# A change to a kernel

A Trainium2 kernel in Tile. Each change is traced through the code before it is run; then its result is given, and at the end why.

## The inputs

From the reference program:

~~~python
D_MODEL = 2048
BATCH = 1
SEQ = 256
DEPTH = 1
MIX_WIDTH = D_MODEL
SSM_WIDTH = MIX_WIDTH // 2
SSM_GROUP = 16
SSM_GROUPS = SSM_WIDTH // SSM_GROUP
SSM_STATE = 64
DT_MIN = 1e-3
DT_MAX = 1e-1
QK_NOPE_DIM = 128
QK_ROPE_DIM = 64
V_HEAD_DIM = 128
MLA_WIDTH = MIX_WIDTH - SSM_WIDTH
MLA_HEADS = MLA_WIDTH // V_HEAD_DIM
Q_LORA_RANK = D_MODEL // 4
KV_LORA_RANK = D_MODEL // 8
ROPE_THETA = 10000.0
Q_BLOCK = 128
IN_WIDTH = SSM_WIDTH + Q_LORA_RANK + KV_LORA_RANK + QK_ROPE_DIM
D_FF = ((8 * D_MODEL // 3 + 255) // 256) * 256
CONV_WIDTH = 3
RMS_EPS = 1e-6
_first_inputs = first_inputs
_narrow_inputs = first_inputs
CHUNK = 64
HEAD_DIM = 64
D_SSD = D_MODEL
D_RWKV = D_MODEL
D_MIX = D_SSD + D_RWKV
SSD_HEADS = D_SSD // HEAD_DIM
SSD_GROUPS = 4
SSD_HPG = SSD_HEADS // SSD_GROUPS
SSD_STATE = 128
CONV_WIDTH_2 = 4
D_XBC = D_SSD + 2 * SSD_GROUPS * SSD_STATE
RWKV_HEADS = D_RWKV // HEAD_DIM
DECAY_LORA = 96
AAA_LORA = 96
GATE_LORA = 256
GATED_NORM_EPS = 1e-5
def setup_inputs(seed=0):
    out = dict(first_inputs(seed))
    for name, value in second_inputs(seed + 1).items():
        if name != "x":
            out[name + "_2"] = value
    return out
def setup_inputs(seed=0):
    import zlib
    import numpy as np
    out = dict(_drawn_inputs(seed))
    spreads = {}
    factors = {}
    for name, (base, spread) in spreads.items():
        noise = np.random.default_rng([zlib.crc32(name.encode()), seed]).standard_normal(out[name].shape)
        drawn = base * np.exp(spread * noise) if base else spread * noise
        out[name] = __import__('jax').numpy.asarray(drawn.astype(out[name].dtype))
    for name, factor in factors.items():
        out[name] = (out[name] * factor).astype(out[name].dtype)
    return out
~~~

## The kernel

This version passes the check below. Parts that the changes do not touch are left out, as marked.

~~~python
import math
from contextlib import ExitStack
import numpy as np
import concourse.bass as bass
import concourse.tile as tile
from concourse import mybir
from concourse._compat import with_exitstack
F32 = mybir.dt.float32
F32R = mybir.dt.float32r
I32 = mybir.dt.int32
AF = mybir.ActivationFunctionType
ALU = mybir.AluOpType
AX = mybir.AxisListType
PSUM = bass.MemoryType.PSUM
P = 128
T = 256
# ... lines 17 to 33 left out
def pack_w(w, k0=0, kn=None):
    kt = w.shape[0] // P
    kn = kt if kn is None else kn
# ... lines 37 to 46 left out
VEC1 = [
# ... lines 48 to 53 left out
    ("w0", 16), ("a0", 16), ("k_k", 16), ("k_a", 16), ("r_k", 16), ("gn_w", 16), ("gn_b", 16),
    ("norm2_g", 16), ("norm_f_g", 16),
]
VOFF = {}
# ... lines 58 to 62 left out
def pack(inp):
# ... lines 64 to 95 left out
    vec.update({
# ... lines 97 to 102 left out
        "k_a": f["rwkv_k_a_2"][0], "r_k": f["rwkv_r_k_2"][0], "gn_w": f["rwkv_gn_w_2"][0],
# ... lines 104 to 122 left out
    g["vec"] = np.ascontiguousarray(np.concatenate([col(vec[n]) for n, _ in VEC1], axis=1))
# ... lines 124 to 130 left out
        np.stack([lam(f["ssm_lambda_re"][0]), lam(f["ssm_lambda_im"][0]), lam(ldt)], axis=1))
    def bl(a):
        return np.moveaxis(gp(a), 4, 1).reshape(P, 32, 16)
    g["ssm_b"] = np.ascontiguousarray(np.stack([bl(f["ssm_b_re"][0]), bl(f["ssm_b_im"][0])], axis=1))
    cr = bl(f["ssm_c_re"][0].transpose(0, 2, 1))
    ci = bl(f["ssm_c_im"][0].transpose(0, 2, 1))
    g["ssm_c"] = np.ascontiguousarray(np.stack([cr, ci], axis=1))
    cz = np.zeros((P, 2, 32, 2, 16), np.float32)
    for i, c in enumerate((cr, ci)):
        cz[:64, i, :, 0] = c[:64]
        cz[64:, i, :, 1] = c[64:]
    g["ssm_cz"] = cz.reshape(P, 2, 32, 32)
    i = np.arange(P)
    ident = np.eye(P, dtype=np.float32)
    rot = np.zeros((P, P), np.float32)
    for m in range(P):
        r = m % 64
        if r < 32:
            rot[m + 32, m] = -1.0
        else:
            rot[m - 32, m] = 1.0
    mask = np.where(i[None, :] <= i[:, None], 0.0, -1e30).astype(np.float32)
    g["cst"] = np.ascontiguousarray(np.concatenate(
        [ident, rot, mask, np.zeros((P, P), np.float32), mask], axis=1))
    i64 = np.arange(64)
    incl = np.tile((i64[:, None] <= i64[None, :]).astype(np.float32), (2, 1))
    strict = np.tile((i64[:, None] < i64[None, :]).astype(np.float32), (2, 1))
    cen = np.kron(np.eye(2), np.eye(64) - 1.0 / 64).astype(np.float32)
    blk = np.kron(np.eye(2), np.ones((64, 64))).astype(np.float32)
    rst = np.broadcast_to((np.arange(T) % 64 != 0).astype(np.float32), (P, T))
    g["cst3"] = np.ascontiguousarray((i[:, None] <= i[None, :]).astype(np.float32))
    g["cst2"] = np.ascontiguousarray(np.concatenate([incl, strict, cen, blk, rst], axis=1))
    return g
# ... lines 164 to 170 stand in the diff
        self.acc = k.t(tag=tag)
    def add(self, src, scale=1.0, on_act=True):
        k, nc = self.k, self.k.nc
        self.i += 1
        sq = self.acc if self.i == 1 else k.t(tag="sq")
        if on_act:
            nc.scalar.activation(sq, src, AF.Square, scale=scale)
        else:
            nc.vector.tensor_tensor(sq, src, src, op=ALU.mult)
        if 1 < self.i < self.n:
            nc.gpsimd.tensor_tensor(self.acc, self.acc, sq, op=ALU.add)
        if self.i == self.n:
            first = self.out is None
            self.out = k.ssq_start() if first else self.out
            for q in (self.acc, sq):
                for b in range(2):
                    c = self.c + b
                    k.mmc(self.out[:, c:c + 1], q[:, b * P:b * P + P], k.ones[:, 0:1],
                          first and b == 0 and q is self.acc, self.last and b == 1 and q is sq)
class K:
    def __init__(self, ctx, tc, A, dbg=None):
        self.tc, self.nc, self.A, self.ctx = tc, tc.nc, A, ctx
        self.dbg = dbg or {}
        E = ctx.enter_context
        self.cst = E(tc.tile_pool(name="cst", bufs=1))
        self.raw = E(tc.tile_pool(name="raw", bufs=4))
        self.wh = E(tc.tile_pool(name="wh", bufs=3))
        self.wl = E(tc.tile_pool(name="wl", bufs=3))
        self.tmp = E(tc.tile_pool(name="tmp", bufs=3))
        self.sm = E(tc.tile_pool(name="sm", bufs=2))
        self.big = E(tc.tile_pool(name="big", bufs=1))
        dr = E(tc.tile_pool(name="dr", bufs=1, space=bass.MemoryType.DRAM))
        self.nd = [dr.tile([32, 32, 32], F32, name=f"n_d{i}") for i in range(8)]
# ... lines 204 to 216 left out
        self.one = False
    def nm(self, s="t"):
        self._n += 1
        return f"{s}{self._n}"
    BUFS = {"lo256": 2, "ev256": 6, "sq256": 2, "ra256": 1, "rb256": 1, "as384": 2, "at384": 1, "ev32": 3, "th256": 2, "s2": 6, "xa256": 1, "xb256": 1, "xc256": 1, "xd256": 1, "xi256": 1,
            **{f"k{i}32": 1 for i in range(1, 10)}}
    def t(self, w=T, tag="t", dt=F32, p=P, bufs=None):
        bufs = bufs or self.BUFS.get(f"{tag}{w}")
        pool = self.tmp if tag in ("lo", "ev", "sq", "th") else self.ph
        return pool.tile([p, w], dt, name=self.nm(tag), tag=f"{tag}{w}", bufs=bufs)
    def s(self, w, tag="s", bufs=None):
        bufs = bufs or self.BUFS.get(f"{tag}{w}")
        pool = self.sm if tag in ("s", "hne", "hoe", "hnl", "hol") else self.ph
        return pool.tile([P, w], F32, name=self.nm(tag), tag=f"{tag}{w}", bufs=bufs or 2)
    def b(self, shape, tag, dt=F32):
        return self.big.tile([P] + list(shape), dt, name=self.nm(tag), tag=tag)
# ... lines 233 to 238 left out
    def ps(self, w=512, tag="pm"):
        b = self.pb[tag].pop(0)
        self.pb[tag].append(b)
        self.banks.remove(b)
        self.banks.append(b)
        return self.pp.tile([P, 512], F32, name=self.nm(tag), tag=f"b{b}")[:, :w]
# ... lines 245 to 247 left out
    def bg(self, n=1):
        for _ in range(n):
            for g in list(self.bgs):
                if next(g, None) is None:
                    self.bgs.remove(g)
    def spawn(self, f):
        self.fibs.append([f, 1])
        self.step(self.fibs[-1])
    def step(self, f):
        n = next(f[0], None)
        if n is None:
# ... lines 259 to 266 left out
    def drain(self, g):
        for _ in g:
# ... lines 269 to 271 left out
    def piece(self, ap, nb):
        nc = self.nc
        r = self.raw.tile([P, KP * P], F32, name=self.nm("raw"), tag="raw")[:, :nb * P]
        h = self.wh.tile([P, KP * P], F32R, name=self.nm("wh"), tag="wh")[:, :nb * P]
        l = self.wl.tile([P, KP * P], F32R, name=self.nm("wl"), tag="wl")[:, :nb * P]
        nc.sync.dma_start(r, ap)
        nc.scalar.activation(h, r, AF.Copy)
# ... lines 279 to 285 left out
    def rows(self, src, k):
        if k % 4 == 0:
            r = self.raw.tile([P, KP * P], F32, name=self.nm("raw"), tag="raw")
# ... lines 289 to 305 left out
    def gemm(self, wap, kt, xs, woff=0, pcs=None):
        p = self.ps(tag="acc")
        for i, (k0, kn) in enumerate([q[:2] for q in pcs] if pcs else ksplit(kt)):
            h, l = pcs[i][2] if pcs else self.piece(wap[:, (woff + k0) * P:(woff + k0 + kn) * P], kn)
            for k in range(kn):
                kk = k0 + k
                self.mm(p, h[:, k * P:k * P + P], l[:, k * P:k * P + P], xs(kk), kk == 0, kk == kt - 1)
                self.tick()
        return p
    def evac(self, p, out, mul=None, eng=None):
        nc = self.nc
        if self.one:
            if mul is None:
                nc.scalar.activation(out, p[:, :T], AF.Copy)
# ... lines 320 to 323 left out
        nc.scalar.activation(lo, p[:, :T], AF.Copy)
        if mul is None:
# ... lines 326 to 330 left out
    def add_h(self, p, n):
        nc = self.nc
        lo = self.t(tag="lo")
        nc.scalar.activation(lo, p[:, :T], AF.Copy)
        nc.vector.tensor_tensor(self.h(n), self.h(n), p[:, T:], op=ALU.add)
        nc.vector.tensor_tensor(self.h(n), self.h(n), lo, op=ALU.add)
    def split(self, dst, src, gain=None):
        nc = self.nc
        if gain is None:
            nc.scalar.activation(dst[:, 0], src, AF.Copy)
            nc.vector.tensor_tensor(dst[:, 1], src, dst[:, 0].bitcast(F32), op=ALU.subtract)
        else:
            i = nc.scalar.activation(dst[:, 0], src, AF.Copy, scale=gain)
            nc.vector.scalar_tensor_tensor(dst[:, 1], src, gain, dst[:, 0].bitcast(F32), ALU.mult, ALU.subtract)
            return i
    def ssq_start(self):
        return self.pn.tile([P, 512], F32, name=self.nm("pn"), tag="pn")
# ... lines 348 to 355 left out
    def bcast(self, r, out, post=None, p=None):
        nc = self.nc
        p = self.ps(T) if p is None else p
        for b in range(2):
            nc.tensor.matmul(p[:, b * P:b * P + P], r[:, b:b + 1].to_broadcast([P, P]), self.ident,
                             start=True, stop=True)
        if post is None:
            nc.scalar.activation(out, p, AF.Copy)
        else:
            nc.scalar.activation(out, p, AF.Copy, scale=post)
    def v(self, name, i=0):
        o, _ = VOFF[name]
        return self.vec[:, o + i:o + i + 1]
# ... lines 369 to 371 left out
    def setup(self):
# ... lines 373 to 380 left out
        nc.scalar.activation(c.tile([P, 1], F32, name="act"), self.mhalf[:, :1], AF.Copy)
        nc.scalar.dma_start(self.vec[:, :16], A["vec"][:, :16])
        self.ident = self.cstt[:, 0:P]
# ... lines 384 to 414 left out
        V = nc.vector
# ... lines 416 to 442 left out
    def ssm_pre(self):
# ... lines 444 to 459 left out
        V = nc.vector
# ... lines 461 to 465 left out
        V.tensor_tensor(x, lr, lr, op=ALU.mult)
        V.tensor_tensor(y, li, li, op=ALU.mult)
        V.tensor_tensor(den, x, y, op=ALU.add)
        V.reciprocal(den, den)
        x, y = self.s(32, "k8"), self.s(32, "k9")
        V.tensor_tensor(x, nr, lr, op=ALU.mult)
        V.tensor_tensor(y, ni, li, op=ALU.mult)
        V.tensor_tensor(x, x, y, op=ALU.add)
        V.tensor_tensor(PZ[:, 0, 3], x, den, op=ALU.mult)
        x, y = self.s(32, "k8"), self.s(32, "k9")
        V.tensor_tensor(x, ni, lr, op=ALU.mult)
        V.tensor_tensor(y, nr, li, op=ALU.mult)
        V.tensor_tensor(x, x, y, op=ALU.subtract)
        V.tensor_tensor(PZ[:, 1, 3], x, den, op=ALU.mult)
        G = nc.vector
# ... lines 481 to 487 left out
        for n in (1, 2, 4):
            x, y = [self.ph.tile([P, 32, 4], F32, name=self.nm("ak"), tag=t, bufs=1)[:, :, :n] for t in ("scx", "scy")]
# ... lines 490 to 493 left out
            x, y = [self.ph.tile([P, 32, 4], F32, name=self.nm("ak"), tag=t, bufs=1)[:, :, :n] for t in ("scx", "scy")]
# ... lines 495 to 518 left out
    def ssm_ef(self, eng, out, pw, m, q, hf, im):
        o = 8 * q + 4 * hf
        sl = slice(o, o + 4)
        def pb(i):
            return pw[:, i, :, sl].rearrange("p s j -> p j s").unsqueeze(3).to_broadcast([P, 4, 4, 16])
        def mb(i):
            return m[:, i, 4 * hf:4 * hf + 4].unsqueeze(2).to_broadcast([P, 4, 4, 16])
        tg = "ef" if eng is self.nc.vector else "eg"
        x = self.ph.tile([P, 4, 4, 16], F32, name=self.nm("ef"), tag=tg + "x", bufs=1)
        y = self.ph.tile([P, 4, 4, 16], F32, name=self.nm("ef"), tag=tg + "y", bufs=1)
# ... lines 529 to 534 left out
    def ssm_batch(self, b):
        nc = self.nc
        V, S = nc.vector, nc.scalar
        Z = self.ph.tile([P, 8, 64], F32, name=self.nm("Z"), tag="Z", bufs=4)
        self.Z.append(Z)
        for q in range(4):
            for s in range(4):
                src = self.u[32 * q:32 * q + 32, 2 * b:2 * b + 2].rearrange("p j (c s) -> p j s c", s=4)[:, :, s]
                dst = Z[32 * s:32 * s + 32, 2 * q:2 * q + 2]
                S.activation(dst, src, AF.Copy)
        sb = self.ph.tile([P, 2, 8, 16], F32, name=self.nm("sb"), tag="sb", bufs=1)
        nc.sync.dma_start(sb, self.A["ssm_b"][:, :, 8 * b:8 * b + 8])
        scz = self.ph.tile([P, 2, 8, 32], F32, name=self.nm("scz"), tag="scz", bufs=1)
        nc.sync.dma_start(scz, self.A["ssm_cz"][:, :, 8 * b:8 * b + 8])
        S.activation(scz[:, 1], scz[:, 1], AF.Copy, scale=-1.0)
        for hf in range(2):
            hs = slice(4 * hf, 4 * hf + 4)
            self.ssm_ef(V, self.Ez[:, 0, hs], self.PZ, sb, b, hf, (0, 1, ALU.subtract))
            self.ssm_ef(V, self.Ez[:, 1, hs], self.PZ, sb, b, hf, (1, 0, ALU.add))
        yield 1
        Ez = self.Ez.rearrange("p r j s g h -> p r j (s g h)")
        pk = self.ps(256, "sp")
# ... lines 557 to 560 left out
        S.activation(self.M0[:, :, 3], pk, AF.Copy)
        for s in range(3):
            S.activation(self.M0[32 * s:32 * s + 32, :, 2], pk[32 * s + 32:32 * s + 64], AF.Copy)
        S.activation(self.M0[0:64, :, 1], pk[64:128], AF.Copy)
        S.activation(self.M0[0:32, :, 0], pk[96:128], AF.Copy)
        ET = []
        for r in range(2):
            for hf in range(2):
                pt = self.ps(tag="sp")
                for i in range(4):
                    nc.tensor.transpose(pt[:, P * i:P * i + P], Ez[:, r, 4 * hf + i], self.ident)
                et = self.ET[:, 2 * r + hf]
                S.activation(et, pt, AF.Copy)
                ET.append(et)
        yield 1
        for r in range(2):
            pv = self.ps(tag="sp")
            for j in range(8):
                self.mmc(pv[:, 64 * j:64 * j + 64], ET[2 * r + j // 4][:, P * (j % 4):P * (j % 4) + P], Z[:, j], True, True)
            dst = self.X[:, r, 8 * b:8 * b + 8]
            S.activation(dst, pv.rearrange("p (j c) -> p j c", j=8), AF.Copy)
        py = self.ps(tag="sp")
# ... lines 583 to 585 left out
        V.tensor_tensor(Z, Z, D, op=ALU.mult)
        V.tensor_tensor(Z, Z, py.rearrange("p (j c) -> p j c", j=8), op=ALU.add)
        yield 1
    def ssm_f(self, i):
        b, hf = divmod(i, 2)
        f = self.Fz[i % 4]
        if hf == 0:
            self.scq = self.ph.tile([P, 2, 8, 16], F32, name=self.nm("scq"), tag="scq", bufs=1)
            self.nc.sync.dma_start(self.scq, self.A["ssm_c"][:, :, 8 * b:8 * b + 8])
            self.nc.scalar.activation(self.scq[:, 1], self.scq[:, 1], AF.Copy, scale=-1.0)
        self.ssm_ef(self.nc.gpsimd, f[:, 0], self.PA, self.scq, b, hf, (0, 1, ALU.add))
        self.ssm_ef(self.nc.gpsimd, f[:, 1], self.PA, self.scq, b, hf, (1, 0, ALU.subtract))
    def ssm_scan(self, b0, nb):
        V = self.nc.vector
# ... lines 600 to 602 left out
        def tmp(w):
            return [self.ph.tile([P, 256], F32, name=self.nm("sc"), tag=t, bufs=1)[:, :w] for t in ("scx", "scy")]
# ... lines 605 to 629 left out
    def ssm_y(self, b):
        nc = self.nc
        X, Z = self.X, self.Z[b]
        py = self.ps(tag="sp")
# ... lines 634 to 641 left out
        py = py.rearrange("p (j c) -> p j c", j=8)
        nc.vector.tensor_tensor(Z[:, :, 1:], Z[:, :, 1:], py[:, :, 1:], op=ALU.add)
    def ssm_g(self, b):
        nc = self.nc
        V, S = nc.vector, nc.scalar
        Z = self.Z[b]
        g = self.ph.tile([P, 8, 64], F32, name=self.nm("sg"), tag="sg", bufs=1)
        S.activation(g, Z, AF.Square)
        V.tensor_scalar(g, g, 0.044715, 1.0, ALU.mult, ALU.add)
        V.tensor_tensor(g, g, Z, op=ALU.mult)
        S.activation(g, g, AF.Tanh, scale=math.sqrt(2.0 / math.pi))
        V.scalar_tensor_tensor(g, g, 1.0, Z, ALU.add, ALU.mult)
        for q in range(4):
            for s in range(4):
                dst = self.u[32 * q:32 * q + 32, 2 * b:2 * b + 2].rearrange("p j (c s) -> p j s c", s=4)[:, :, s]
                sl = slice(32 * s, 32 * s + 32)
                S.activation(dst, g[sl, 2 * q:2 * q + 2], AF.Copy)
        for j in range(2 * b, 2 * b + 2):
            self.split(self.gl[:, j], self.u[:, j])
    def glu_tile(self, n):
# ... lines 662 to 665 left out
        nc.scalar.activation(s, s, AF.Tanh, scale=0.25, bias=self.bglu[:, n:n + 1])
# ... lines 667 to 680 left out
    def rope(self, x, outs):
        nc = self.nc
        p = self.ps(T)
# ... lines 684 to 687 left out
        for o, sl in outs:
            nc.vector.tensor_tensor(o, a[sl], b[sl], op=ALU.add)
# ... lines 690 to 701 left out
    def mla_proj(self):
        nc, A = self.nc, self.A
        self.kn = self.b([8, T], "xx0")
        self.qn = self.b([8, T], "xx1")
        for i in range(2):
            h, l = self.piece(A["w_ukv_k"][i], 8)
            for n in range(4):
                p = self.ps(tag="acc")
# ... lines 710 to 713 left out
            yield 1
        self.vv = self.b([2, 1024], "xx2")
        for i in range(2):
            h, l = self.piece(A["w_ukv_v"][i], 8)
            for b in range(2):
                p = self.ps(tag="acc")
# ... lines 720 to 726 left out
                nc.scalar.activation(self.vv[:, b, 512 * i:512 * i + 512], p, AF.Copy)
            yield 1
        self.qp = self.b([4, T], "xx3")
        for i in (4, 5, 0, 1, 2, 3):
            h, l = self.piece(A["w_uq"][i], 8)
            for n in range(2):
                p = self.ps(tag="acc")
# ... lines 734 to 743 left out
            yield 1
    def attn_p(self, h):
        nc = self.nc
        V, G = nc.vector, nc.gpsimd
        ps = self.ps(384)
        for b, (o, kl) in enumerate(((0, 128), (128, 256))):
            sl = slice(b * P, b * P + P)
            nc.tensor.matmul(ps[:, o:o + kl], self.qn[:, h, sl], self.kn[:, h, :kl], start=True, stop=False)
            nc.tensor.matmul(ps[:, o:o + kl], self.qp[:, h // 2, sl], self.kpe[h % 2][:, :kl],
                             start=False, stop=True)
        s = self.t(384, "as")
        V.scalar_tensor_tensor(s, ps, 192 ** -0.5, self.mask, ALU.mult, ALU.add)
# ... lines 756 to 765 left out
    def attn_o(self, h, s):
        nc = self.nc
        pt = self.ps(384, "sp")
        for i in range(3):
            nc.tensor.transpose(pt[:, P * i:P * i + P], s[:, P * i:P * i + P], self.ident)
        st = self.t(384, "at")
        nc.scalar.activation(st, pt, AF.Copy)
        po = self.ps(T, "sp")
        vh = self.vv[:, :, h * P:h * P + P]
        nc.tensor.matmul(po[:, :P], vh[:, 0], st[:, :P], start=True, stop=True)
        nc.tensor.matmul(po[:, P:], vh[:, 0], st[:, P:2 * P], start=True, stop=False)
        nc.tensor.matmul(po[:, P:], vh[:, 1], st[:, 2 * P:], start=False, stop=True)
        y = self.t(tag="ev")
        nc.scalar.activation(y, po, AF.Copy)
# ... lines 780 to 783 left out
    def xx_new(self):
        ts = [self.b([4, 2, T], f"xx{i}", F32R) for i in range(4)]
        return lambda k: ts[k // 4][:, k % 4]
    def block1_mix(self):
        nc, A = self.nc, self.A
        self.one = True
# ... lines 790 to 825 left out
        for i, n in enumerate((12, 13, 14, 8, 9, 10, 11)):
# ... lines 827 to 849 left out
        self.ym, ps = [], []
        for i in range(10):
# ... lines 852 to 858 left out
            if i > 5:
                ps += [self.attn_p(2 * i - 12), self.attn_p(2 * i - 11)]
            if i > 6 and i < 9:
                for h in (2 * i - 14, 2 * i - 13):
                    self.attn_o(h, ps[h])
        self.ym.append(self.b([4, 2, T], "B0", F32R))
        for h in range(4, 8):
            self.attn_o(h, ps[h])
        self.ys = [self.ssm.tile([P, 4, 2, T], F32R, name=self.nm("ys"), tag=t) for t in ("FA", "FB")]
# ... lines 868 to 894 left out
        self.one = False
# ... lines 896 to 899 left out
    def ffn1(self, xx, pst):
# ... lines 901 to 910 left out
        for half in range(2):
            a0, a1 = self.b([4, 2, T], "B0", F32R), self.b([4, 2, T], "B1", F32R)
            a2 = self.b([8, 2, T], "X", F32R)
            a3 = self.f.tile([P, 6, 2, T], F32R, name=self.nm("ac"), tag="ac")
# ... lines 915 to 917 left out
            for i in range(22):
                gv = []
                for j, (n, rr) in enumerate(((22 * half + i, r), (NF1 + 22 * half + i, rh))):
# ... lines 921 to 923 left out
                    y = self.f.tile([P, T], F32, name=self.nm("cv"), tag="cv", bufs=4)
                    b = self.v("ffn_conv_b", n) if j == 0 else cbh[:, n - NF1:n - NF1 + 1]
                    nc.scalar.activation(y, a, AF.Identity, scale=self.v("ffn_conv_w2", n), bias=b)
# ... lines 927 to 931 left out
                th = self.f.tile([P, T], F32, name=self.nm("th"), tag="th", bufs=2)
                nc.scalar.activation(th, gv[0], AF.Tanh, scale=0.5)
# ... lines 934 to 957 left out
    def block2_pre(self, p1):
# ... lines 959 to 980 left out
        o, _ = VOFF["conv2_w0"]
# ... lines 982 to 1002 left out
    def shift_mix(self, p, out, i, scaled=True):
        nc = self.nc
        a = self.rms(p, scaled)
        nc.scalar.activation(out, a, AF.Copy, scale=self.omm[:, i:i + 1])
        nc.vector.scalar_tensor_tensor(out[:, 1:], a[:, :T - 1], self.v("mu", i), out[:, 1:], ALU.mult, ALU.add)
    def conv_silu(self, p, out, i, scaled=True):
# ... lines 1009 to 1013 left out
        nc.scalar.activation(y, a, AF.Identity, scale=w(3), bias=w(4))
# ... lines 1015 to 1020 left out
    def ssd_dt(self, x):
        nc = self.nc
        V = nc.vector
# ... lines 1024 to 1032 left out
        V.tensor_tensor(s, s, e, op=ALU.mult)
        V.tensor_tensor(q, s, s, op=ALU.mult)
# ... lines 1035 to 1046 left out
        for b in range(2):
            sl = slice(b * P, b * P + P)
            V.tensor_tensor_scan(self.CS[:, sl], self.ones, da[:, sl], 0.0, ALU.mult, ALU.add)
# ... lines 1050 to 1054 left out
        hd = self.ident[:, 96:]
        p = self.ps(160, "pst")
        for i, src in enumerate((self.CS[:, :P], self.CS[:, P:], dt[:, :P], dt[:, P:], dd)):
            nc.tensor.matmul(p[:, 32 * i:32 * i + 32], src, hd, start=True, stop=True)
        tk = c.tile([P, 5, 32], F32, name="tk")
        nc.scalar.activation(tk, p.rearrange("p (i h) -> p i h", i=5), AF.Copy)
        self.CSS, self.DTS, self.DDS = tk[:, 0:2], tk[:, 2:4], tk[:, 4]
    def ssd_group(self, g, pb, pc):
# ... lines 1063 to 1067 left out
        p = self.ps(384, "pcs")
        nc.tensor.transpose(p[:, :P], B[:, :P], self.ident)
        for b in range(2):
            sl = slice(b * P, b * P + P)
            nc.tensor.matmul(p[:, P + b * P:2 * P + b * P], B[:, sl], C[:, sl], start=True, stop=True)
        nc.scalar.activation(self.BT[:, g], p[:, :P], AF.Copy)
# ... lines 1074 to 1076 left out
    def ssd_pair(self, j, px, pz):
        nc = self.nc
        V = nc.vector
        g = j // 4
        cb = self.sd.tile([P, 2, T], F32, name=self.nm("cb"), tag="cb", bufs=3)
# ... lines 1082 to 1085 left out
        nc.scalar.activation(th, pz[:, :T], AF.Tanh, scale=0.5)
        V.scalar_tensor_tensor(zh, th, 1.0, pz[:, :T], ALU.add, ALU.mult)
        yield 1
        pt = self.ps(T, "pt")
        for b in range(2):
            nc.tensor.transpose(pt[:, b * P:b * P + P], x[:, b * P:b * P + P], self.ident)
        p4 = pt.rearrange("p (c h q) -> p c h q", c=2, h=2)
        xd = self.sd.tile([P, 2, P], F32, name=self.nm("xd"), tag="xd", bufs=2)
# ... lines 1094 to 1100 left out
        for h in range(2):
            hs = slice(64 * h, 64 * h + 64)
            nc.scalar.activation(ecs[hs], cb[hs, h, P:], AF.Exp)
        d = self.sd.tile([P, 2, 2, P], F32, name=self.nm("sd"), tag="sd", bufs=2)
# ... lines 1105 to 1111 left out
        yield 1
        pst = self.ps(T, "pst")
        nc.tensor.matmul(pst[:, :P], self.BT[:, g], xe, start=True, stop=True)
        H = self.t(P, "sH", bufs=2)
        nc.scalar.activation(H, pst[:, :P], AF.Copy)
        yd = self.ps(T, "py")
        for b in range(2):
            for h in range(2):
                hs = slice(64 * h, 64 * h + 64)
                nc.tensor.matmul(yd[hs, P * b:P * b + P], xd[:, b, hs], d[:, h, b], start=True, stop=True)
        yield 1
# ... lines 1123 to 1126 left out
        y = self.sd.tile([P, T], F32, name=self.nm("yg"), tag="yg", bufs=5)
# ... lines 1128 to 1132 left out
        yield 1
        if j % 4 == 3:
            rb = self.t(tag="rb", bufs=1)
            self.bcast(self.rsqrt(self.pgs.out, 512, eps=1e-5), rb, p=self.pgs.out[:, T:])
            for i, y in enumerate(self.ygs):
                nc.gpsimd.tensor_tensor(y, y, rb, op=ALU.mult)
                nc.sync.dma_start(self.ysd[:, j - 3 + i], y)
            yield 1
    def ssd_phase(self, xx):
        nc, A = self.nc, self.A
        W = A["w_in2"]
        self.tri = self.sd.tile([P, P], F32, name="tri")
        nc.scalar.dma_start(self.tri, A["cst3"])
        p = self.gemm(W[0], 16, xx)
        x0 = self.t(tag="ev")
        xs = self.x16()
        self.shift_mix(p, x0, 48, False)
        self.rescale(xs, range(4))
        self.twd = self.m2.tile([P, T], F32, name="twd")
        nc.scalar.activation(self.twd, x0, AF.Tanh)
        self.ssd_dt(x0)
        self.tad = self.m2.tile([P, T], F32, name="tad")
        self.shift_mix(self.gemm(W[1], 16, xx), self.tad, 49, False)
        self.rescale(xs, range(4, 8))
        self.tgd = self.m2.tile([P, 2, T], F32, name="tgd")
        for i in range(2):
            x0 = self.t(tag="ev")
            self.shift_mix(self.gemm(W[2 + i], 16, xx), x0, 50 + i, False)
            self.rescale(xs, range(8 + 4 * i, 12 + 4 * i))
            nc.scalar.activation(x0, x0, AF.Tanh, scale=0.5)
            nc.vector.tensor_scalar(self.tgd[:, i], x0, 1.0, 0.5, ALU.add, ALU.mult)
        self.CC = self.b([8, T], "hh0")
        self.BT = self.b([4, P], "hh1")
        for g in range(4):
            pb = self.gemm(W[4 + g], 16, xx)
            pc = self.gemm(W[8 + g], 16, xx)
            self.ssd_group(g, pb, pc)
        for j in range(16):
            px = self.gemm(W[12 + j], 16, xs)
            pz = self.gemm(W[28 + j], 16, xs)
            for _ in self.ssd_pair(j, px, pz):
                pass
# ... lines 1175 to 1183 stand in the diff
        x = self.b([4, 4, 2, 64], "hh0")
        self.AR = [x[:, i] for i in range(4)] + [c.tile([P, 4, 2, 64], F32, name="AR4")]
        x = self.b([8, T], "hh1")
        self.Nc, self.L = sets(x[:, 0:4]), sets(x[:, 4:8])
        self.Gs = self.b([4, 2, 4, 64], "xx2")
        self.UV = self.b([4, 2, 4, 64], "xx3")
        nc.gpsimd.memset(self.L, 0.0)
        self.cen2 = c.tile([P, 64], F32, name="cen2")
        nc.gpsimd.tensor_tensor(self.cen2, self.cen[:, :64], self.cen[:, 64:], op=ALU.add)
        self.id2 = c.tile([P, 64], F32, name="id2")
        nc.gpsimd.tensor_tensor(self.id2, self.ident[:, :64], self.ident[:, 64:], op=ALU.add)
        self.D0 = c.tile([P, 8, 48], F32, name="D0")
        nc.gpsimd.memset(self.D0, 0.0)
        self.um = c.tile([P, 1], F32, name="um")
        nc.gpsimd.memset(self.um, 0.0)
        for b in range(4):
            nc.gpsimd.memset(self.D0[32 * b:32 * b + 32].rearrange("p a t -> p (a t)")[:, 16 + b % 2::50], 1.0)
            nc.gpsimd.memset(self.um[32 * b:32 * b + 16], 1.0)
        self.pcb = [self.ps(tag="pc") for _ in range(2)]
    def pair(self, out, lhsT, rhs, start=True, stop=True):
        for h in range(2):
            hs = slice(64 * h, 64 * h + 64)
            self.nc.tensor.matmul(out[hs], lhsT[hs], rhs[hs], start=start, stop=stop)
    def pair2(self, out, lhsT, rhs, start=True, stop=True):
        for h in range(2):
            self.nc.tensor.matmul(out[64 * h:64 * h + 64], lhsT(h), rhs(h), start=start, stop=stop)
    def rt(self, name, w=T, bufs=4):
        return self.rw.tile([P, w], F32, name=self.nm(name), tag=name, bufs=bufs)
    def rv(self, tag="rv", bufs=11):
        return self.rw.tile([P, T], F32, name=self.nm(tag), tag=tag, bufs=bufs)
    @staticmethod
    def c4(x):
        return x.rearrange("p (c t) -> p c t", c=4)
    def head_scale(self, p, sqs, tg, floor=None):
        nc = self.nc
        n = 4 * len(sqs)
        for i, sq in enumerate(sqs):
# ... lines 1221 to 1230 left out
        nc.scalar.activation(du.rearrange("p (b t) -> p b t", t=64), n3.unsqueeze(2).to_broadcast([P, n, 64]), AF.Copy)
        def spread(q):
            for b in range(n // 2):
                nc.tensor.transpose(q[:, b * P:b * P + P], du[:, b * P:b * P + P], self.ident)
            return q
        return spread
    def rwkv_k(self, st, pk):
        nc, A = self.nc, self.A
        V, G, S = nc.vector, nc.gpsimd, nc.scalar
        c4 = self.c4
        j = st["j"]
        k = st["k"] = self.rv("kvr", 8)
        self.shift_mix(pk, k, 16 + j)
        sq = self.t(tag="sq")
        S.activation(sq, k, AF.Square, scale=self.v("k_k", j))
        pw = self.ssq_start()
        lw = st["lw"]
        nc.tensor.matmul(pw[:, :T], lw[:, 0:P], self.twd, start=True, stop=True)
        nc.tensor.matmul(pw[:, T:], lw[:, P:], self.tad, start=True, stop=True)
        cx = self.rv()
        S.activation(cx, pw[:, :T], AF.Tanh, scale=0.5, bias=self.hw0[:, j:j + 1])
        V.tensor_scalar(cx, cx, 1.0, -0.5 * math.exp(-0.5), ALU.add, ALU.mult)
        a2 = self.rv()
        S.activation(a2, pw[:, T:], AF.Tanh, scale=0.5, bias=self.ha0[:, j:j + 1])
        Pt, Pi = st["Pt"], st["Pi"] = self.rv(), self.rv()
        V.tensor_tensor_scan(Pi, self.rst, cx, 0.0, ALU.mult, ALU.add)
        G.tensor_tensor(cx, Pi, cx, op=ALU.subtract)
        S.activation(cx, cx, AF.Exp)
        S.activation(Pt, Pi, AF.Exp)
        S.activation(Pi, Pi, AF.Exp, scale=-1.0)
        PC = st["PC"] = self.rt("PC", 4)
        G.tensor_scalar(PC, Pt[:, 63::64], 1.0, None, ALU.mult)
        yield TK[0]
        p = self.ssq_start()
        spread = self.head_scale(p, [sq], "e", floor=1e-24)
        yield TK[1]
        pn = spread(p[:, T:])
        kk = self.rv()
        V.scalar_tensor_tensor(kk, k, self.v("k_k", j), pn, ALU.mult, ALU.mult)
        V.scalar_tensor_tensor(st["AR"][:, :, 0], c4(kk), -1.0, c4(cx), ALU.mult, ALU.mult)
        V.scalar_tensor_tensor(kk, a2, 1.0, kk, ALU.add, ALU.mult)
        S.activation(a2, a2, AF.Identity, scale=self.hka[:, j:j + 1], bias=self.oka[:, j:j + 1])
# ... lines 1273 to 1282 stand in the diff
        self.shift_mix(pv, v, 32 + st["j"])
        yield TK[2][st["j"] % 2]
# ... lines 1285 to 1292 stand in the diff
        nc = self.nc
# ... lines 1294 to 1300 stand in the diff
        V.tensor_tensor(AR[:, :, 1], c4(r), c4(st["Pt"]), op=ALU.mult)
# ... lines 1302 to 1337 stand in the diff
        V.tensor_tensor(bon, pb, st["v"], op=ALU.mult)
    def rwkv_group(self, g):
        nc, A = self.nc, self.A
        V, G, S = nc.vector, nc.gpsimd, nc.scalar
        N = self.rw.tile([P, 16, 32], F32, name=self.nm("N"), tag="N", bufs=1)
        nf = self.nd[g].rearrange("k s t -> k (s t)")
        for b in range(4):
            u = 528 * (b // 2)
            nc.sync.dma_start(N[32 * b:32 * b + 32].rearrange("p s t -> p (s t)")[:, :496], nf[:, u:u + 496])
        D = self.rw.tile([P, 8, 48], F32, name=self.nm("D"), tag="D", bufs=1)
        S.activation(D, self.D0, AF.Copy)
        for s in range(15):
            m, na = 15 - s, s // 2 + 1
            t = self.rw.tile([P, 64], F32, name=self.nm("ti"), tag="ti", bufs=1)
            t = t[:, :na * m].rearrange("p (i t) -> p i t", i=na)
            V.tensor_tensor(t, D[:, 0:na, 16 + s:17 + s].to_broadcast([P, na, m]),
                            N[:, s:s + 1, s + 1:16].to_broadcast([P, na, m]), op=ALU.mult)
            V.tensor_tensor(D[:, 0:na, 17 + s:32], D[:, 0:na, 17 + s:32], t, op=ALU.add)
        for b in range(4):
            dst = self.nd2[g].rearrange("k (u a b) t -> u b k a t", u=2, b=2)[b // 2, b % 2]
            o = 16 - 16 * (b // 2)
            nc.sync.dma_start(dst, D[32 * b:32 * b + 32, :, o:o + 32])
        sl = slice(2 * (g % 2), 2 * (g % 2) + 2)
        Lg, Ng = self.L[:, sl], self.Nc[:, sl]
        lo = [slice(64 * h, 64 * h + 32) for h in range(2)]
        hi = [slice(64 * h + 32, 64 * h + 64) for h in range(2)]
        Ld = self.rw.tile([P, 2, 4, 32], F32, name=self.nm("Ld"), tag="Ld", bufs=1)
        for h in range(2):
            for sb, sr in enumerate((lo[h], hi[h])):
                for i in range(2):
                    o = 16 * i + 4 * (2 * h + sb)
                    nc.sync.dma_start(Ld[sr, i], self.nd2[g][o:o + 4].rearrange("c s t -> s c t"))
        yield TK[6]
        def zt(i):
            return self.rw.tile([P, 2, 4, 32], F32, name=self.nm("zt"), tag=f"zt{i}", bufs=1)
        def flipped():
            t = zt(0)
            V.transpose(t.rearrange("p i c t -> p (i c t)"), Ld.rearrange("p i c t -> p (i c t)"))
            return t
        t1, t2 = flipped(), zt(1)
        p = self.ps(tag="pz").rearrange("p (a i c t) -> p a i c t", a=2, i=2, c=4)
        ic = [(i, c, h) for i in range(2) for c in range(4) for h in range(2)]
        qs = [(i, c, sr, 32 * sb) for i, c, h in ic for sb, sr in enumerate((lo[h], hi[h]))]
        for i, c, sr, o in qs:
            nc.tensor.matmul(p[sr, 0, i, c], Ng[sr, i, c, o:o + 32], t1[sr, i, c], start=True, stop=True)
        S.activation(t2, p[:, 0], AF.Copy)
        yield TK[7]
        for i, c, sr, o in qs:
            nc.tensor.matmul(p[sr, 1, i, c], t2[sr, i, c], Ld[sr, i, c], start=True, stop=True)
        V.scalar_tensor_tensor(Ld[:, :, :, 16:], p[:, 1, :, :, 16:], self.um, Ld[:, :, :, 16:], ALU.mult, ALU.add)
        t1, t2 = flipped(), zt(1)
        for h in range(2):
            S.activation(Lg[lo[h], :, :, :32], Ld[lo[h]], AF.Copy)
            S.activation(Lg[hi[h], :, :, 32:], Ld[hi[h]], AF.Copy)
        yield TK[7]
        p = self.ps(tag="pz").rearrange("p (a i c t) -> p a i c t", a=2, i=2, c=4)
        for i, c, h in ic:
            nc.tensor.matmul(p[hi[h], 0, i, c], Ng[lo[h], i, c, 32:], t1[lo[h], i, c], start=True, stop=True)
        for h in range(2):
            S.activation(t2[hi[h]], p[hi[h], 0], AF.Copy)
        yield TK[7]
        for i, c, h in ic:
            nc.tensor.matmul(p[lo[h], 1, i, c], t2[hi[h], i, c], Ld[hi[h], i, c], start=True, stop=True)
        for h in range(2):
            S.activation(Lg[lo[h], :, :, 32:], p[lo[h], 1], AF.Copy)
        ts = [self.rs_.pop(2 * g + i) for i in range(2)]
        halves = [slice(64 * h, 64 * h + 64) for h in range(2)]
        WS = self.pcb[0][:, :P].rearrange("p (i n) -> p i n", i=2)
        py = self.pcb[1].rearrange("p (i c n) -> p i c n", i=2, c=4)
        UV = self.UV[:, sl]
        def sv(w=64, tag="sv", bufs=6):
            return self.rw.tile([P, w], F32, name=self.nm(tag), tag=tag, bufs=bufs)
        Sc = [None, None]
# ... lines 1411 to 1417 stand in the diff
                    Ct[i] = sv()
                    S.activation(Ct[i], Sc[i], AF.Copy, scale=t["PC"][:, c:c + 1])
            V.tensor_copy(ws, WS)
            yield TK[8][0]
            for i in range(2):
                self.pair(WS[:, i], Lg[:, i, c], ws[:, i])
            for h, hs in enumerate(halves):
                V.tensor_copy(UV[hs, :, h, c], WS[hs])
            yield TK[8][1]
            if c < 3:
                for i, t in enumerate(ts):
                    self.pair2(WS[:, i], lambda h: t["BK"][:, h, c], lambda h: t["UV"][:, h, c])
                Sn = [sv(), sv()]
                for i, t in enumerate(ts):
                    PC = t["PC"][:, c:c + 1]
                    if c:
                        V.scalar_tensor_tensor(Sn[i], WS[:, i], PC, Ct[i], ALU.mult, ALU.add)
                    else:
                        V.tensor_scalar(Sn[i], WS[:, i], PC, None, ALU.mult)
            for i, t in enumerate(ts):
                self.pair2(py[:, i, c], lambda h: t["UV"][:, h, c], lambda h: t["Gs"][:, h, c], not i and not c, False)
            if c:
                for i, t in enumerate(ts):
                    self.pair(py[:, i, c], Sc[i], t["AR"][:, c, 1], False, c == 3 and i == 1)
            Sc = Sn
            if c < 3:
                yield TK[8][2]
        ys, sq = [self.rt("yc", bufs=4) for _ in range(2)], self.rt("sqc", 512, bufs=1)
        for i in range(2):
            S.activation(ys[i], py[:, i], AF.Copy)
            S.activation(sq[:, T * i:T * i + T], ys[i], AF.Square)
        lw = self.rt("lw2", 512, 1)
        for i in range(2):
            nc.sync.dma_start(lw[:, 256 * i:256 * i + 256], A["lora"][2 * g + i][:, 256:])
        yield TK[9]
        spread = self.head_scale(self.pcb[1], [sq[:, :T], sq[:, T:]], "l")
        yield TK[10]
        pn = spread(self.ps())
        pg = self.ps()
        for i in range(2):
            for k in range(2):
                nc.tensor.matmul(pg[:, T * i:T * i + T], lw[:, 256 * i + P * k:256 * i + P * k + P], self.tgd[:, k],
                                 start=k == 0, stop=k == 1)
        for i, y in enumerate(ys):
            j = 2 * g + i
            V.scalar_tensor_tensor(y, y, self.v("gn_w", j), pn[:, T * i:T * i + T], ALU.mult, ALU.mult)
            V.scalar_tensor_tensor(y, y, self.v("gn_b", j), ts[i]["bon"], ALU.add, ALU.add)
            V.tensor_tensor(y, y, pg[:, T * i:T * i + T], op=ALU.mult)
            nc.sync.dma_start(self.yrd[:, j], y)
    def rwkv_phase(self, xx):
        nc, V = self.nc, self.nc.vector
        W = self.A["w_in2"]
        self.rwkv_alloc()
        self.rs_ = {}
        with self.tc.manual_schedule(engines={mybir.EngineType.PE}):
            def lora(j):
                t = self.t(tag="th")
                nc.sync.dma_start(t, self.A["lora"][j][:, 0:256])
# ... lines 1476 to 1482 stand in the diff
                if j < 15:
                    lw = lora(j + 1)
                self.spawn(self.rwkv_k(st, self.gemm(W[60 + j], 16, xx)))
                self.spawn(self.rwkv_v(st, self.gemm(W[76 + j], 16, xx)))
                self.spawn(self.rwkv_r(st, self.gemm(W[44 + j], 16, xx)))
            xs = self.x16()
            for k in range(16):
                t = self.rows(self.ysd, k)
                self.split(xs(k), t, self.v("ssd_norm_g", k))
            for n in range(16):
                h = self.t(tag="ev")
                nc.sync.dma_start(h, self.hd[:, n])
                V.scalar_tensor_tensor(h, h, self.v("final_norm_w", n), self.R1, ALU.mult, ALU.mult)
                V.tensor_tensor(h, h, self.gemm(self.A["w_out2"][n], 16, xs)[:, :T], op=ALU.add)
                nc.sync.dma_start(self.hd2[:, n], h)
            while self.fibs:
                self.tick()
    def h_load(self):
        nc = self.nc
        self.setup2()
        self.hh = [self.b([8, T], f"hh{i}") for i in range(2)]
        for i in range(2):
            nc.scalar.dma_start(self.hh[i], self.A["h2T"][:, 8 * i:8 * i + 8])
        xx = self.xx_new()
        cg = self.big.tile([P, 16], F32, name="cg")
        nc.vector.tensor_tensor(cg, self.vs("final_norm_w"), self.vs("norm1_g"), op=ALU.mult)
        with ExitStack() as es:
            self.ph = es.enter_context(self.tc.tile_pool(name="hl", bufs=1))
            q1 = Sums(self, 16, last=False)
            q2 = Sums(self, 16, 2, "qb", True)
            for n in range(16):
                self.split(xx(n), self.h(n), cg[:, n:n + 1])
                q1.add(self.h(n))
# ... lines 1516 to 1518 left out
    def block2(self, xx, p1, upto=99):
# ... lines 1520 to 1522 left out
        with ExitStack() as es0:
            self.m2 = es0.enter_context(self.tc.tile_pool(name="m2", bufs=1))
            with ExitStack() as es:
                self.psum(acc=2, pm=1, pt=1, pcs=1, py=1, pst=1)
# ... lines 1527 to 1533 left out
            with ExitStack() as es:
                self.rw = self.ph = es.enter_context(self.tc.tile_pool(name="rw", bufs=1))
# ... lines 1536 to 1556 left out
        V = nc.vector
# ... lines 1558 to 1572 left out
    def ffn2(self):
        nc, A = self.nc, self.A
        V, G = nc.vector, nc.gpsimd
# ... lines 1576 to 1579 left out
        for half in range(2):
            a1 = self.xx_new()
            a2 = self.f.tile([P, 6, 2, T], F32R, name=self.nm("ac"), tag="ac")
            def ac(k, a1=a1, a2=a2):
                return a1(k) if k < 16 else a2[:, k - 16]
            for i in range(22):
# ... lines 1586 to 1588 left out
                nc.scalar.activation(th, g, AF.Tanh, scale=0.5)
# ... lines 1590 to 1595 left out
            for n in range(16):
# ... lines 1597 to 1604 left out
                nc.scalar.activation(self.h(n), self.h(n), AF.Copy, scale=self.v("norm_f_g", n))
# ... lines 1606 to 1608 left out
        for i, m in enumerate((1, 1, 2, 2, 2, 2, 2, 2, 1, 1)):
            hs = self.hh[n // 8][:, n % 8:n % 8 + m]
            V.tensor_tensor(hs, hs, self.R1.unsqueeze(1).to_broadcast([P, m, T]), op=ALU.mult)
            (nc.scalar if i % 2 else nc.sync).dma_start(self.A["out"][:, n:n + m], hs)
# ... lines 1613 to 1650 left out
~~~

## The check

Each version is built for the chip and then run in the instruction-level simulator with its race detector on. The run must end, and the outputs must be finite and agree with the reference within bounds. A version can fail by a data race, a semaphore race, a deadlock, NaN or inf, wrong values, a read of memory that it has not written, or a refusal by the build. The simulator fills memory that was never written with NaN and refuses most reads of bytes that still belong to an earlier tile. Tile gives a tile its slot at its first write; tiles of one tag take their slots in the order in which the code first writes them, while other ready work may be reordered; a deadlock over slots is found when the kernel is built. The race detector takes semaphore waits and drains, with what follows from them, as order. Queue order serves between TensorE's matmuls and transposes, except in the row-tile case below; on another engine it does not order a compute instruction's write after an earlier compute instruction's read, whatever the distance. It also counts as data races, when nothing orders them, two engines on one PSUM bank and 32-partition quadrant, reads included; two matmuls from different row tiles of one tiling mode into one bank and quadrant; and two Pool instructions in which different Q7 cores both read or both write the same 16 partitions, the cores being counted from each operand's start partition. A wait on an engine's compute instruction covers its earlier compute instructions. Most reads of SBUF or PSUM bytes last written under another tensor's name are refused, padding included.

## Change 1, to the kernel above

~~~diff
--- before.py
+++ after.py
@@ -164,7 +164,7 @@
 X0 = [(0, 2, 0, 4), (2, 2, 4, 4), (4, 4, 8, 8), (8, 4, 0, 0), (12, 4, 0, 0)]
 PB = [0.0, 0.625, 1.0, 1.0, 0.625, 0.625]
 EV = [(1, 2), (1, 4, 5, 8), 4, 1]
-TK = [18, 17, (44, 19), (34, 12), 6, 10, 56, 7, (7, 7, 7), 14, 16]
+TK = [18, 17, (44, 19), (34, 12), 12, 14, 56, 7, (7, 7, 7), 14, 16]
 class Sums:
     def __init__(self, k, n, c=0, tag="qa", out=None, last=True):
         self.k, self.n, self.c, self.i, self.out, self.last = k, n, c, 0, out, last
@@ -1175,9 +1175,7 @@
         return xs
     def rwkv_alloc(self):
         nc, c = self.nc, self.rw
-        bk = self.b([8, T], "xx0").rearrange("p (s c) t -> p s (c t)", s=4).rearrange("p s (c t) -> p s c t", c=4)
-        nc.gpsimd.memset(bk, 0.0)
-        self.bz, self.kz = bk[:, 0:2], bk[:, 2:4]
+        self.z = self.b([4, 4, 2, 64], "xx0")
         def sets(x):
             return x.rearrange("p i (c t) -> p i c t", c=4)
         self.BK = self.b([8, T], "xx1").rearrange("p (i h) t -> p i h t", i=4).rearrange("p i h (c n) -> p i h c n", c=4)
@@ -1273,10 +1271,10 @@
         V.tensor_tensor(k, k, a2, op=ALU.mult)
         for h in range(2):
             hs = slice(64 * h, 64 * h + 64)
-            V.scalar_tensor_tensor(st["bz"][hs, :, hs], c4(kk)[hs], 0.5, c4(Pi)[hs], ALU.mult, ALU.mult)
+            V.scalar_tensor_tensor(st["z"][hs, :, h], c4(kk)[hs], 0.5, c4(Pi)[hs], ALU.mult, ALU.mult)
         for h in range(2):
             hs = slice(64 * h, 64 * h + 64)
-            V.tensor_tensor(st["kz"][hs, :, hs], c4(k)[hs], c4(Pi)[hs], op=ALU.mult)
+            V.tensor_tensor(st["z"][hs, :, 1 - h], c4(k)[hs], c4(Pi)[hs], op=ALU.mult)
     def rwkv_v(self, st, pv):
         nc = self.nc
         v = st["v"] = self.rv("kvr", 8)
@@ -1285,8 +1283,6 @@
         pt = self.ps(T).rearrange("p (c n) -> p c n", c=4)
         for c in range(4):
             self.pair(pt[:, c], self.c4(v)[:, c], self.cen2)
-        Vc = st["Vc"] = self.rw.tile([P, 4, 64], F32, name=self.nm("Vc"), tag="Vc", bufs=4)
-        nc.scalar.activation(Vc, pt, AF.Copy)
         for h in range(2):
             nc.scalar.activation(st["UV"][64 - 64 * h:128 - 64 * h, h], pt[64 * h:64 * h + 64], AF.Copy)
     def rwkv_r(self, st, pr):
@@ -1294,7 +1290,7 @@
         V, S = nc.vector, nc.scalar
         c4 = self.c4
         j = st["j"]
-        AR, Nc, Gs, BK, bz, kz = [st[x] for x in ("AR", "Nc", "Gs", "BK", "bz", "kz")]
+        AR, Nc, Gs, BK, z = [st[x] for x in ("AR", "Nc", "Gs", "BK", "z")]
         halves = [slice(64 * h, 64 * h + 64) for h in range(2)]
         r = self.rv("kvr", 8)
         self.shift_mix(pr, r, j)
@@ -1302,36 +1298,32 @@
         yield TK[3][j % 2]
         inc = self.incl.unsqueeze(1).to_broadcast([P, 4, 64])
         stt = self.strict.unsqueeze(1).to_broadcast([P, 4, 64])
-        for z in (bz, kz):
-            p = self.ps()
-            for c in range(4):
-                nc.tensor.matmul(p[:, P * c:P * c + P], z[:, c], AR[:, c].rearrange("p a t -> p (a t)"),
-                                 start=True, stop=True)
-            pg = p.rearrange("p (c a t) -> p c a t", c=4, a=2)
-            if z is bz:
-                V.tensor_tensor(Nc, pg[:, :, 0], stt, op=ALU.mult)
-                for h in range(2):
-                    for sb in range(2):
-                        r0 = 64 * h + 32 * sb
-                        o = 16 * (j % 2) + (2 * h + sb) * 4
-                        nc.sync.dma_start(self.nd[j // 2][o:o + 4].rearrange("c s t -> s c t"),
-                                          Nc[r0:r0 + 32, :, 32 * sb:32 * sb + 32])
-                V.scalar_tensor_tensor(r, r, self.v("r_k", j), st["k"], ALU.mult, ALU.mult)
-                if j % 2:
-                    self.spawn(self.rwkv_group(j // 2))
-            else:
-                Km = st["Km"] = self.rw.tile([P, 4, 64], F32, name=self.nm("Km"), tag="Km", bufs=4)
-                V.tensor_tensor(Km, pg[:, :, 0], stt, op=ALU.mult)
+        Km = st["Km"] = self.rw.tile([P, 4, 64], F32, name=self.nm("Km"), tag="Km", bufs=4)
+        pg = [self.ps().rearrange("p (c a t) -> p c a t", c=4, a=2) for _ in halves]
+        for c in range(4):
             for h, hs in enumerate(halves):
-                V.tensor_tensor(Gs[halves[h ^ (z is kz)], h], pg[hs, :, 1], inc[hs], op=ALU.mult)
-            yield TK[4]
-        for z, sw in ((bz, 0), (kz, 1)):
-            pt = self.ps(384).rearrange("p (c n) -> p c n", c=3)
-            for c in range(3):
-                nc.tensor.transpose(pt[:, c], z[:, c], self.ident)
-            for h, hs in enumerate(halves):
-                S.activation(BK[halves[h ^ sw], h, 0:3], pt[hs, :, hs], AF.Copy)
-            yield TK[5]
+                nc.tensor.matmul(pg[h][:, c].rearrange("p a t -> p (a t)"), z[hs, c].rearrange("p a t -> p (a t)"),
+                                 AR[hs, c].rearrange("p a t -> p (a t)"), start=True, stop=True)
+        for h, hs in enumerate(halves):
+            os = halves[1 - h]
+            V.tensor_tensor(Nc[hs], pg[h][hs, :, 0], stt[hs], op=ALU.mult)
+            V.tensor_tensor(Km[os], pg[h][os, :, 0], stt[os], op=ALU.mult)
+            V.tensor_tensor(Gs[:, h], pg[h][:, :, 1], inc, op=ALU.mult)
+        for h in range(2):
+            for sb in range(2):
+                r0 = 64 * h + 32 * sb
+                o = 16 * (j % 2) + (2 * h + sb) * 4
+                nc.sync.dma_start(self.nd[j // 2][o:o + 4].rearrange("c s t -> s c t"),
+                                  Nc[r0:r0 + 32, :, 32 * sb:32 * sb + 32])
+        V.scalar_tensor_tensor(r, r, self.v("r_k", j), st["k"], ALU.mult, ALU.mult)
+        if j % 2:
+            self.spawn(self.rwkv_group(j // 2))
+        yield TK[4]
+        pt = self.ps(384).rearrange("p (c n) -> p c n", c=3)
+        for c in range(3):
+            nc.tensor.transpose(pt[:, c], z[:, c].rearrange("p a t -> p (a t)"), self.ident)
+        S.activation(BK[:, :, 0:3], pt.rearrange("p c (h n) -> p h c n", h=2), AF.Copy)
+        yield TK[5]
         pb = self.ps(T)
         nc.tensor.matmul(pb, self.blk, r, start=True, stop=True)
         bon = st["bon"] = self.rt("bon", bufs=6)
@@ -1411,7 +1403,8 @@
         for c in range(4):
             ws, Ct = sv(P, "ws", 2).rearrange("p (i n) -> p i n", i=2), [None, None]
             for i, t in enumerate(ts):
-                self.pair(WS[:, i], t["Km"][:, c], t["Vc"][:, c], True, not c)
+                self.pair2(WS[:, i], lambda h: t["Km"][halves[1 - h], c], lambda h: t["UV"][halves[1 - h], h, c],
+                           True, not c)
                 if c:
                     self.pair(WS[:, i], t["AR"][:, c, 0], Sc[i], False)
                 if 0 < c < 3:
@@ -1476,7 +1469,7 @@
                 return t
             lw = lora(0)
             for j in range(16):
-                st = dict(j=j, lw=lw, bz=self.bz[:, j % 2], kz=self.kz[:, j % 2], AR=self.AR[j % 5])
+                st = dict(j=j, lw=lw, z=self.z[:, j % 4], AR=self.AR[j % 5])
                 for x in ("Nc", "Gs", "UV", "BK"):
                     st[x] = getattr(self, x)[:, j % 4]
                 self.rs_[j] = st
~~~

### Trace

1. The hunks, in order.
- `TK`: entries 4 and 5 go from 6, 10 to 12, 14. They set how many gemm ticks `rwkv_r` sleeps.
- `rwkv_alloc`: the zeroed `bz`/`kz` (two sets each) become `self.z`, shape [128, 4, 4, 2, 64], tag `xx0`, four sets, no memset.
- `rwkv_k`: writes go to `z[hs, :, h]` (b) and `z[hs, :, 1 - h]` (k).
- `rwkv_v`: `Vc` and its ScalarE copy are removed.
- `rwkv_r`: one stage of K=64 matmuls into two PSUM tiles `pg[0]`, `pg[1]`; new writes of `Nc`, `Km`, `Gs`; three transposes and one copy into `BK`; two yields fewer.
- `rwkv_group`: the first `WS` matmul becomes `pair2` on `Km` and `UV`.
- `rwkv_phase`: `z` set `j % 4`.

2. Size and coverage of `z`. 4·4·2·64 = 2048 floats, 8 KiB, equal to the old [8, 256]. Is any byte read unwritten without the memset? Partitions 0-63 get b in slot 0 and k in slot 1. Partitions 64-127 get b in slot 1 and k in slot 0. All four chunks are written, so each set is full before `rwkv_r` reads it. Reuse distance grows from 2 to 4 trips.

3. The `pg` matmuls. For h=0, `lhsT` is `z[0:64, c]`, [64, 128], and `rhs` is `AR[0:64, c]`, [64, 128]. Output partitions 0-63 are b·AR of head 0, and 64-127 are k·AR. For h=1, slot 0 is k, so partitions 0-63 are k·AR and 64-127 are b·AR. Both operands start on the same partition. Columns are 128c to 128c+127, and c=3 ends at 512, inside one bank. Each matmul has `start=True, stop=True`, so cleared bits harm no open group.

4. Do two row tiles meet in one bank? h=0 (rows 0-63) writes all quadrants of `pg[0]`, and h=1 (rows 64-127) all quadrants of `pg[1]`. They are two tiles from two `self.ps()` calls, and `ps` rotates `self.pb["pm"]`. The number of `pm` banks in this phase is set in left-out lines. `pn = spread(self.ps())` followed by `pg = self.ps()` in `rwkv_group` has both tiles read in one loop, which suggests that the tag holds at least two. The alternating writes land in different banks.

5. Values. `Nc[hs]` takes `pg[h][hs, :, 0]`, b·a of head h, as before. `Km[os]` takes `pg[h][os, :, 0]`, k·a of head h, now on the opposite half. `Gs[:, h]` holds b·r on half h and k·r on half 1-h, matching the old `halves[h ^ (z is kz)]`. `incl` and `strict` are tiled twice over 128 partitions, so any half carries the mask. Only VectorE reads the `pg` banks, with one PSUM input per instruction.

6. `BK`. The transpose of `z[:, c]` puts index (a, t) on partitions and the source partition on columns. Columns 0-63 (head 0) have b on partitions 0-63 and k on 64-127. Columns 64-127 (head 1) have k on 0-63 and b on 64-127. The old copies gave `BK[halves[h], h]` = b and `BK[halves[1-h], h]` = k, which is the same layout. The output [128, 2, 3, 64] matches the rearranged `pt`. Chunk 3 is read only under `c < 3`, so never.

7. `WS` operands. `t["UV"][halves[1 - h], h, c]` is written in `rwkv_v` by `st["UV"][64 - 64 * h:128 - 64 * h, h]` from the same `pt[hs]` that filled `Vc`. The later `V.tensor_copy(UV[hs, :, h, c], WS[hs])` writes the other half. The product is unchanged in value.

8. Row tiles of the new `pair2`. `pair2` writes `out[64h:64h+64]` from operands on `halves[1 - h]`. For h=0 the rows are 64-127 and the output is quadrants 0-1 of bank `pcb[0]`. For h=1 the rows are 0-63 and the output is quadrants 2-3. Shape is K=64, M=64, N=64. The old `pair` had rows equal to the output half, so each quadrant was fed from one row tile only.

9. Trip c=0. i=0 and i=1 issue (rows hi → quadrants 0-1) and (rows lo → quadrants 2-3) twice, so each quadrant sees one row tile. The next matmuls, `pair(WS[:, i], Lg[:, i, c], ws[:, i])`, have rows lo → quadrants 0-1, a different row tile. They read `ws`, written by `V.tensor_copy(ws, WS)`, which waits on the `pair2` writes. That chain of semaphores orders them.

10. Trip c=1. The TensorE queue for i=0 is:
- `pair2` h=0: rows 64-127 → `WS[0:64, 0]`, start.
- `pair2` h=1: rows 0-63 → `WS[64:128, 0]`, start.
- `self.pair(WS[:, i], t["AR"][:, c, 0], Sc[i], False)` h=0: rows 0-63 → `WS[0:64, 0]`, accumulate.
- the same with h=1: rows 64-127 → `WS[64:128, 0]`, accumulate.

The first and third write the same bank, quadrants and columns from different row tiles. `AR[hs, c, 0]` is [64, 64] and `Sc[hs]` is [64, 64], so both run in the 64×64 tiling mode. The Trainium skill, "PSUM — Partial Sum Buffer", states that different row tiles may not access one bank at the same time, that software must synchronise them, and that such a pair raises the collision error.

11. Does a wait order that pair? The third matmul waits on `Sc[i]`, written by `V.tensor_scalar(Sn[i], WS[:, i], PC, ...)` in trip c=0, before the c=1 `pair2`. That wait covers only earlier matmuls. `AR` was written long before. No VectorE or ScalarE access to `WS` stands between the two matmuls, and there is no drain or yield. Both write one tile, so only TensorE queue order links them, and the check excludes queue order across row tiles. The second and fourth matmuls repeat the fault on quadrants 2-3. Then i=1's `pair2` (rows hi → quadrants 0-1) follows i=0's `pair` (rows lo → quadrants 0-1) in the same bank, a further conflict. Trips c=2 and c=3 repeat it, in every group from g=0.

12. Slots and timing. The old sleeps summed 2·6 + 2·10 = 32 ticks, and the new sum 12 + 14 = 26. The group now spawns in the only stage, at the same tick as before. `Km` and `Gs` of the odd j are written before the spawn. `BK` is written 12 ticks later, well before the group's `TK[6]` = 56 sleep ends. `Km` keeps 4 slots and is first written slightly earlier than before. Removing `Vc` frees 4 KiB, and its removed copy carried no wait that `UV`'s copies on the same engine lack. Taking two `pm` banks together makes each new tile wait on earlier readers. A cycle there cannot be traced, since the bank counts are left out.

13. Weighing. Coverage, layouts and values close in steps 2 to 7. A slot deadlock is possible but not shown by the printed lines. The row-tile conflict on `WS` follows from program order alone, on every schedule, first at g=0, c=1. The forecast is a data race on bank `pcb[0]` between the new `pair2` and the following `pair`.

Verdict before the run: it fails with a data race (chance of passing: 10 in 100).

### Result

The version failed with a data race.

~~~text
PsumBankConflict: PSUM bank conflict (core 0): PE WRITE(pc2957_16321) and the earlier PE WRITE(pc2957_16321) both use PSUM bank 7, partitions 0-31, and nothing orders them: the earlier instruction is PE instruction #9933 and engine PE is only synchronized with PE instructions through #9918. PSUM collision: two Tensor Engine matmuls from different row tiles (stationary operands at SBUF partitions 64 and 0, tiling mode 64x64) write the same PSUM bank quadrant (partitions 0-63 and 0-63) without ordering. The PE array runs different row tiles of one tiling mode concurrently; on trn2 this is NRT error 1004 (PSUM_COLLISION) at 4 or more fp32 columns per matmul and silently wrong sums at 1-2 columns.
Prior Instruction I-17760 :  PE Matmult out=[dt.float32@pc2957_16321_set:[[512, 64], [1, 64]]] in=[dt.float32@xx32956_16303_set+131136:[[2048, 64], [1, 64]], dt.float32@Km3026_16737_set+16448:[[256, 64], [1, 64]]] start_tensor_calc=True stop_tensor_calc=False tile_size=(64, 64) tile_position=(64, 0) 
Current Instruction I-17762 :  PE Matmult out=[dt.float32@pc2957_16321_set:[[512, 64], [1, 64]]] in=[dt.float32@sv3158_17633_set:[[64, 64], [1, 64]], dt.float32@hh02953_16299_set+128:[[2048, 64], [1, 64]]] start_tensor_calc=False stop_tensor_calc=True tile_size=(64, 64) tile_position=(0, 0) 
~~~

## Trying a fix

Steps 8, 10 and 11 found this fault. Instruction I-17760 reads `Km` at SBUF partition 64, and I-17762 reads `AR` (`hh0`) and `Sc` (`sv`) at 0; both write partitions 0-63 of bank 7 with only queue order between. The repair needs `Km` and V on the output's half.

~~~diff
--- before.py
+++ after.py
@@ -1284,4 +1284,6 @@
         for c in range(4):
             self.pair(pt[:, c], self.c4(v)[:, c], self.cen2)
+        Vc = st["Vc"] = self.rw.tile([P, 4, 64], F32, name=self.nm("Vc"), tag="Vc", bufs=4)
+        nc.scalar.activation(Vc, pt, AF.Copy)
         for h in range(2):
             nc.scalar.activation(st["UV"][64 - 64 * h:128 - 64 * h, h], pt[64 * h:64 * h + 64], AF.Copy)
@@ -1308,5 +1310,5 @@
             os = halves[1 - h]
             V.tensor_tensor(Nc[hs], pg[h][hs, :, 0], stt[hs], op=ALU.mult)
-            V.tensor_tensor(Km[os], pg[h][os, :, 0], stt[os], op=ALU.mult)
+            V.tensor_tensor(Km[hs], pg[h][os, :, 0], stt[os], op=ALU.mult)
             V.tensor_tensor(Gs[:, h], pg[h][:, :, 1], inc, op=ALU.mult)
         for h in range(2):
@@ -1404,6 +1406,5 @@
             ws, Ct = sv(P, "ws", 2).rearrange("p (i n) -> p i n", i=2), [None, None]
             for i, t in enumerate(ts):
-                self.pair2(WS[:, i], lambda h: t["Km"][halves[1 - h], c], lambda h: t["UV"][halves[1 - h], h, c],
-                           True, not c)
+                self.pair(WS[:, i], t["Km"][:, c], t["Vc"][:, c], True, not c)
                 if c:
                     self.pair(WS[:, i], t["AR"][:, c, 0], Sc[i], False)
~~~

The VectorE multiply moves `Km` to half h, as the old `Gs` writes did, and `Vc` holds V there, so every `pair` into `WS` feeds an output half from its own row tile. `Vc` takes back its four slots, 4 KiB, and `z` is no larger than the old `bk`, so space matches the original. A slot wait could still show, and, since the run stopped in the first group, so could a later conflict in the paired `pg` banks; the original slot distances make that unlikely. Chance of passing: 86 in 100.

The patched version passed the check.

The pass confirms that the patch cures the fault under the check; it was not run on a chip. It gives up the change's removal of `Vc` with its copy, and the reading of V from `UV`. The K=64 stage, the four `z` sets and the single `BK` copy stay. "The repair needs `Km` and V on the output's half" is too strong: the product in a PSUM tile of its own, copied out and added on VectorE, would also separate the row tiles.

## Why change 1 failed

The rule is in the message and in the Trainium skill, "PSUM — Partial Sum Buffer", which agree: different row tiles of one tiling mode need synchronisation on one bank and quadrant. Before the change the `AR` matmul was safe because `pair` took `Km` and `Vc` from the output's own half.

The fault can show on a chip too: these matmuls write 64 fp32 columns, and that page gives error 1004 from 4 columns up.

The trace in hindsight. The forecast before the first run was right. Steps 10 and 11 decided it and hold.

Step 4 inferred at least two `pm` banks, a count set in left-out lines. Step 12 left a slot cycle open for the same reason. The failing version built, so no slot deadlock arose. The patched version, with `Vc` back, built too and passed. It keeps both `pg` tiles and their matmuls, so the pass bears out that these do not conflict.

Step 11's further conflicts (quadrants 2-3, i=1 after i=0, c=2 and c=3) were not reported, since the run stopped at the first. The patched version has none of them, because each 64x64 write into `WS` now comes from `pair`, on the output's own half.

To carry over. When a change moves the operands of a matmul with K of 64 or less to other partitions, or its output to another bank or quadrant, list the row tile of each other matmul of the same tiling mode that writes that bank and quadrant, not just the neighbouring ones. Two different row tiles there need an order beyond the queue's, by a semaphore wait or a drain, or else operands moved onto one row tile, or outputs in different quadrants or in separate PSUM tiles.
